# A change to a kernel

A Trainium2 kernel in raw Bass. Each change is traced through the code before it is run; then its result is given, and at the end why.

## The inputs

From the reference program:

~~~python
D_MODEL = 1024
BATCH = 1
SEQ = 256
DEPTH = 1
GLA_HEADS = 4
GLA_DK = 64
GLA_DV = 128
GLA_RANK = 16
GLA_TAU = 16.0
GLA_CHUNK = 64
MOBA_HEADS = 8
MOBA_HD = 64
MOBA_BLOCK = 256
MOBA_TOPK = 3
MOBA_QCHUNK = 64
ROPE_THETA = 10000.0
MIX_WIDTH = GLA_HEADS * GLA_DV + MOBA_HEADS * MOBA_HD
IN_SPLITS = (GLA_HEADS * GLA_DK, GLA_HEADS * GLA_DK, GLA_HEADS * GLA_DV, GLA_HEADS * GLA_DV,
             GLA_RANK, MOBA_HEADS * MOBA_HD, MOBA_HEADS * MOBA_HD, MOBA_HEADS * MOBA_HD)
IN_WIDTH = sum(IN_SPLITS)
PEER_HEADS = 8
PEER_NKEYS = 128
PEER_N = PEER_NKEYS * PEER_NKEYS
PEER_QDIM = 256
PEER_TOPK = 16
PEER_TOKCHUNK = 128
EPS = 1e-6
DEPTH_2 = 2
PLE_DIM = 256
BLOCK = 128
SB_HEADS = 8
SB_DIM = 64
SB_WIDTH = SB_HEADS * SB_DIM
HG_HEADS = 4
HG_DK = 128
HG_DV = 128
HG_QK = HG_HEADS * HG_DK
HG_V = HG_HEADS * HG_DV
HG_CHUNK = 64
AB_SPLITS = [SB_WIDTH] * 3 + [HG_QK] * 2 + [HG_V] * 2
AB_IN = sum(AB_SPLITS)
AB_OUT = SB_WIDTH + HG_V
SW_HEADS = 16
SW_KV_HEADS = 4
def setup_inputs(seed=0):
    out = dict(first_inputs(seed))
    for name, value in second_inputs(seed + 1).items():
        if name != "x":
            out[name + "_2"] = value
    return out
def setup_inputs(seed=0):
    import zlib
    import numpy as np
    out = dict(_drawn_inputs(seed))
    spreads = {}
    factors = {'gla_b_alpha': 2.838,
     'gla_out_norm_w': 4.944,
     'moba_q_norm_w': 8.0,
     'moba_k_norm_w': 8.0,
     'mix_scale': 5.554,
     'norm2_w': 25.589,
     'mix_norm_2': 3.925,
     'hg_out_norm_2': 7.07,
     'q_norm_2': 8.0,
     'k_norm_2': 8.0,
     'sinks_2': 64.0,
     'ffn_norm_2': 3.456,
     'ffn_conv_b_2': 3.612,
     'ple_norm_2': 64.0,
     'rel_bias_2': 4.992}
    for name, (base, spread) in spreads.items():
        noise = np.random.default_rng([zlib.crc32(name.encode()), seed]).standard_normal(out[name].shape)
        drawn = base * np.exp(spread * noise) if base else spread * noise
        out[name] = __import__('jax').numpy.asarray(drawn.astype(out[name].dtype))
    for name, factor in factors.items():
        out[name] = (out[name] * factor).astype(out[name].dtype)
    return out
~~~

## The kernel

This version passes the check below. Parts that the changes do not touch are left out, as marked.

~~~python
from contextlib import ExitStack
import numpy as np
import concourse.bass as bass
from concourse import mybir
F32 = mybir.dt.float32
F32R = mybir.dt.float32r
U32 = mybir.dt.uint32
ALU = mybir.AluOpType
ACT = mybir.ActivationFunctionType
AX = mybir.AxisListType.X
P = 128
D = 1024
S = 256
TT = S // P
KC = D // P
EPS = 1e-6
NEG = -1e30
GH, GDK, GDV, GRANK, CH = 4, 64, 128, 16, 64
HD = 64
PH, NKEYS, TOPK = 8, 128, 16
UNITS = TT * PH
SWH, SWKV, WIN, NBUCK = 16, 4, 128, 32
DFF = 2816
FT = DFF // P
LEVELS = [1, 2, 4, 8, 16, 32]
BANK = 512
PLAN = [("vecs", 1), ("norm0_0", 2), ("norm0_1", 2), ("win", 2), ("gr", 1), ("conv", 1), ("relb", 1),
        ("win_1", 1), ("alpha", 1), ("win_1b", 1), ("win_2", 2), ("gla_cum", 2), ("gla_dec", 1), ("win_3", 4), ("win_5", 1), ("gla_T", 2), ("mb_T", 4), ("win_5b", 1),
        ("mb_L0", 2), ("mb_L1", 4), ("gla_A", 2), ("mb_P0", 2), ("gla_U", 3), ("mb_O0", 1), ("mb_P1", 4), ("gla_O", 2), ("mb_O1", 1),
        ("mix0", 4), ("wout", 3), ("norm1_0", 2), ("wout_last", 1), ("subk", 1), ("norm1_1", 2), ("score_first", 1), ("subk_rest", 3),
        ("query_1", 1), ("query_0", 1), ("query_2", 1), ("score_1", 1), ("score_0", 1), ("query_3", 1), ("score_2", 1),
        ("query_4", 1), ("score_3", 1), ("query_5", 1), ("score_4", 1), ("query_6", 1), ("score_5", 1), ("query_7", 1),
        ("score_6", 1), ("score_7", 1),
        ("peer_0", 2), ("norm2_0", 2), ("peer_1", 2),
        ("norm2_1", 2), ("ab_0", 2), ("ab_1", 2), ("ab_2", 1), ("sb_T", 4), ("ab_2b", 1), ("sb_Z", 6), ("ab_3", 2),
        ("ab_4", 2), ("ab_5", 1), ("sb_C", 6), ("ab_5b", 1), ("ab_6", 1), ("hg_B", 2), ("hg_T", 4), ("ab_6b", 1), ("hg_suf", 2),
        ("sb_O", 2), ("hg_D", 2), ("hg_R3", 2), ("hg_L0", 2), ("hg_L1", 2), ("hg_R4", 2), ("hg_L2", 2), ("hg_U", 3), ("hg_L3", 2),
        ("hg_R5", 2), ("hg_L4", 2), ("hg_L5", 2),
        ("mix1", 2), ("hg_O", 2),
        ("mix1b", 2), ("about", 3), ("norm3_0", 2), ("about_last", 1), ("norm3_1", 2), ("up0", 2 * FT),
# ... lines 41 to 47 stand in the diff
         ("down1_0", 2), ("norm7_0", 2), ("down1_1", 2), ("pT1", 1), ("gate1_first", 1), ("norm7_1", 2), ("gate1_mid", 1),
         ("proj1_0", 2), ("gate1", 2), ("proj1_1", 2)]
J, N = {}, {}
_at = 0
for _name, _n in PLAN:
    J[_name], N[_name] = _at, _n
    _at += _n
END = {k: J[k] + N[k] for k in J}
def tile_job(name, n, t):
    if name == "win":
        if n in (1, 5):
            return (J[f"win_{n}"], J[f"win_{n}b"])[t]
        return t + (J["win"] if n == 0 else J["win_2"] if n == 2 else J["win_3"] + 2 * (n - 3))
    if name in ("wout", "about", "cout"):
        return J[name + "_last"] if n == t == 1 else J[name] + 2 * t + n
    if name == "ab":
        return J[f"ab_{n}b"] if t and f"ab_{n}b" in J else J[f"ab_{n}"] + t
    if name.startswith("gate"):
        return (J[name + "_first"], J[name + "_mid"], J[name], J[name] + 1)[2 * t + n]
    if n == 2:
        return J["c_2b"] if t else J["c_2"]
    return J[name + "_first"] if n == t == 0 else J[name] + 2 * n + t - 1
def query_job(m):
    return J[f"query_{m}"]
def score_job(m):
    return J[f"score_{m}"]
def shape_constants():
    i = np.arange(P)
    s, t = i[:, None], i[None, :]
    same = (s // CH) == (t // CH)
    cols, at = [], {}
    def put(name, a):
        at[name] = (sum(c.shape[1] for c in cols), a.shape[1])
        cols.append(a.astype(np.float32))
    put("ident", np.eye(P))
    put("cum", same & (s <= t))
    put("suf", same & (s > t))
    put("incl", s >= t)
    put("ones", np.ones((P, P)))
    put("before", s < t)
    put("before_add", np.where(s < t, 0.0, NEG))
    put("causal_add", np.concatenate([np.zeros((P, P)), np.where(t <= s, 0.0, NEG)], 1))
    half = HD // 2
    inv = (np.float32(10000.0) ** (-np.arange(half, dtype=np.float32) / np.float32(half))).astype(np.float32)
    pos = np.arange(S, dtype=np.float32).reshape(TT, P)
    ang = pos[:, :, None] * inv[None, None, :]
    put("cos", np.cos(ang).transpose(1, 0, 2).reshape(P, -1))
    put("sin", np.sin(ang).transpose(1, 0, 2).reshape(P, -1))
    put("head_rows", np.stack([(i // GDK) == (h % 2) for h in range(GH)], 1))
    put("chunk_rows", np.stack([(i // CH) == c for c in range(2)], 1))
    put("iota", np.tile(np.arange(TOPK), (P, 1)))
    small = np.concatenate(cols, 1)
    levels = []
    for half_block in LEVELS:
        b = 2 * half_block
        levels.append((s // b == t // b) & (s % b < half_block) & (t % b >= half_block))
    for half_block in LEVELS[3:]:
        b = 2 * half_block
        ref = t // b * b + half_block - 1
        levels.append(((ref < s) & (s <= t)) | ((t < s) & (s <= ref)))
    levels = np.concatenate(levels, 1).astype(np.float32)
    u = np.arange(3 * P)
    dist = 2 * WIN - 1 - u
    band = (dist >= 0) & (dist < WIN)
    exact = NBUCK // 2
    large = exact + (np.log(np.maximum(dist, exact) / exact) / np.log(WIN / exact) * (NBUCK - exact)).astype(np.int32)
    bucket = np.where(dist < exact, np.maximum(dist, 0), np.minimum(large, NBUCK - 1))
    onehot = ((np.arange(NBUCK)[:, None] == bucket[None, :]) & band[None, :]).astype(np.float32)
    outside = np.tile(np.where(band, 0.0, NEG), (SWH, 1)).astype(np.float32)
    return small, at, levels, onehot, outside
def build(nc, a, out, at):
    ctx = ExitStack()
    with ctx:
        sems = {}
        def sem(name):
            if name not in sems:
                sems[name] = ctx.enter_context(nc.semaphore(name))
            return sems[name]
        def sb(name, shape, dt=F32):
            return ctx.enter_context(nc.sbuf_tensor(name, shape, dt))
# ... lines 128 to 166 left out
        PS = ctx.enter_context(nc.psum_tensor("ps", [P, 8, BANK], F32))
# ... lines 168 to 288 left out
        pe_done, evac_done = sem("pe_done"), sem("evac_done")
# ... lines 290 to 327 left out
        PIECES += [x for n in range(2) for x in chunk("cout", n, ((3, 0), (1, 2))[n], a["c_w_out_2"][0], 512 * n)]
# ... lines 329 to 388 left out
        def _(sp):
# ... lines 390 to 495 left out
            for p in range(4):
                load("cout", p)
# ... lines 498 to 504 left out
        def _(pool):
            def split(name, n, first=0):
                w = pieces[name, n]
                pool.wait_ge(raw_loaded[w.r], w.landed)
                pool.wait_ge(hi_ready[w.h], w.count)
                for c0 in range(first, HALF, BANK):
                    c = slice(c0, c0 + BANK)
                    ins = pool.tensor_tensor(w.lo[:, c], w.raw[:, c], w.hi[:, c].bitcast(F32), ALU.subtract)
                ins.then_inc(lo_ready[w.h], 1)
# ... lines 514 to 610 left out
            for l in range(2):
# ... lines 612 to 633 left out
                if l == 0:
# ... lines 635 to 637 left out
                    split("cout", 0)
                    pool.wait_ge(evac_done, END["sw_O0"])
                    split("cout", 1)
                    pool.wait_ge(sem("att_max"), TT + 3)
                    split("cout", 2)
        @block.scalar
        def _(act):
# ... lines 645 to 704 left out
            def split(name, n):
                split_hi(act, act.copy, name, n)
# ... lines 707 to 990 left out
                    step(i, RING, None)
                step(UP_BODIES - 1, RING, ring[RING * UP_BODIES:])
                step(UP_BODIES, FT % RING, ring[RING * UP_BODIES + RING:])
                for n in range(RING, FP):
                    split(f"down{l}", n)
            def gate_sigmoid(l, n, t):
                j = tile_job(f"gate{l}", n, t)
                act.wait_ge(pe_done, j + 1)
                act.wait_ge(evac_done, j)
                act.wait_ge(sem("norm_rstd"), roots[4 + 3 * l, t])
                nc.scalar.activation(GATE[:, t, n * BANK:(n + 1) * BANK], PS[:, j % 8, :], ACT.Sigmoid,
                                     scale=root_col(t)).then_inc(evac_done, 1)
            def act_ple(l, k):
                sqrt_table()
                split(f"gate{l}", 0)
                norm_root(k, 0, added(J[f"down{l}_0"]), added(J[f"down{l}_0"] + 1))
                for p in range(1, 3):
                    split(f"gate{l}", p)
                norm_hi(k, 0)
                split(f"proj{l}", 0)
                norm_root(k, 1, added(J[f"down{l}_1"]), added(J[f"down{l}_1"] + 1))
                split(f"gate{l}", 3)
                gate_sigmoid(l, 0, 0)
                norm_hi(k, 1)
                gate_sigmoid(l, 1, 0)
                if l == 0:
                    sqrt_table()
                    norm_root(5, 0, (sem("ple_added"), 1), (sem("ple_added"), 2))
                gate_sigmoid(l, 0, 1)
                if l == 0:
                    for p in range(2):
                        split("c", p)
                gate_sigmoid(l, 1, 1)
                if l == 0:
                    norm_hi(5, 0)
                    split("c", 2)
                    sqrt_table()
                    norm_hi(5, 1)
                    norm_root(5, 1, (sem("ple_added"), 3), (sem("ple_added"), 4))
                    split("c", 3)
            act_ffn(0, 3, "about")
            act_ple(0, 4)
            def window_square(n, t):
                j = tile_job("c", n, t)
                act.wait_ge(pe_done, j + 1)
                act.wait_ge(sem("norm_rstd"), roots[5, t])
                nc.scalar.activation(WINDOW_SQUARES[n][t], PS[:, j % 8, 0:BANK if n else 256], ACT.Square,
                                     scale=root_col(t)).then_inc(sem("window_squares"), 1)
            def window_root(n, t):
                root(*window_stats(n, t)[::-1], HD)
            def window_columns(j, n, dst):
                for m in range(n):
                    act.wait_ge(pe_done, j + m + 1)
                    act.wait_ge(evac_done, j + m)
                    act.copy(dst[:, 2 * m:2 * m + 2, :],
                             PS[:, (j + m) % 8, :].rearrange("p (c t) -> p c t", c=2)).then_inc(evac_done, 1)
            def window_key_pairs(j):
                for m in range(2):
                    act.wait_ge(pe_done, j + m + 1)
                    act.wait_ge(evac_done, j + m)
                    act.copy(KT[:, 2 * m:2 * m + 2, :], PS[:, (j + m) % 8, :].rearrange("p (c t) -> p c t", c=2)).then_inc(evac_done, 1)
            for t in range(TT):
                window_square(0, t)
                window_root(0, t)
            for p in range(4, 6):
                split("c", p)
            for t in range(TT):
                window_square(1, t)
                window_root(1, t)
            window_key_pairs(J["sw_K"])
            window_columns(J["sw_Q0"], 2, QT[:, 0:4])
            window_square(2, 0)
            window_root(2, 0)
            split("cout", 0)
            window_square(2, 1)
            window_root(2, 1)
            split("cout", 1)
            exp_unit(0, sink=True)
            window_columns(J["sw_Q1"], 2, QT[:, 4:8])
            weights_out(J["sw_P0"], 0, 0)
# ... lines 1071 to 1080 stand in the diff
            act_ffn(1, 6, "cout")
            act_ple(1, 7)
        @block.vector
        def _(v):
            own, counts = [0], {}
            def step(ins, s=None, wait=True):
                s = s or "dve_chain"
                counts[s] = counts.get(s, 0) + 1
                ins.then_inc(sem(s), 1)
                if wait:
                    v.wait_ge(sem(s), counts[s])
            def bank(j):
                v.wait_ge(pe_done, j + 1)
                return PS[:, j % 8, :]
            def freed(ins, j, wait=False):
                ins.then_inc(evac_done, 1)
                if wait:
                    v.wait_ge(evac_done, j + 1)
            def bc(ap, n, axis=2):
                x = ap.unsqueeze(axis)
                shape = list(x.shape)
                shape[axis] = n
                return x.broadcast_to(shape)
            norm_no = [0]
            def reciprocal_root(dst, src):
                norm_no[0] += 1
                v.wait_ge(sem("root_done"), norm_no[0])
                step(nc.vector.reciprocal(dst, src))
            def transposed(j, n, dst, col=None):
                for m in range(n):
                    src = bank(j + m)[:, :].rearrange("p (c t) -> p c t", c=2)
                    d = dst[:, 2 * m:2 * m + 2, :]
                    if col is None:
                        freed(nc.vector.tensor_copy(d, src), j + m)
                    else:
                        freed(nc.vector.tensor_tensor(d, src, bc(VEC[:, col + 2 * m:col + 2 * m + 2], S), ALU.mult), j + m)
                v.wait_ge(evac_done, j + n)
            def key_pairs(j, n, dst):
                for m in range(n):
                    src = bank(j + m).rearrange("p (c t) -> p c t", c=2)
                    for par in range(2):
                        d = dst[:, 4 * m:4 * m + 4, :].rearrange("p (c h) t -> p c h t", h=2)[:, :, par, :]
                        ins = nc.vector.tensor_scalar(d, src, const("head_rows")[:, par:par + 1], None, ALU.mult)
                    freed(ins, j + m)
                v.wait_ge(evac_done, j + n)
            hi_no = [0]
            def x_lo(j, col=None, pairs=PAIRS):
                v.wait_ge(evac_done, j)
                for n, m in enumerate(pairs):
                    src = bank(j + n)
                    hi_no[0] += 1
                    v.wait_ge(sem("x_hi_ready"), hi_no[0])
                    if col is None:
                        ins = nc.vector.tensor_tensor(XLO[:, 2 * m:2 * m + 2, :], src.rearrange("p (c t) -> p c t", c=2),
                                                      XHI[:, 2 * m:2 * m + 2, :].bitcast(F32), ALU.subtract)
                    for c in range(0 if col is None else 2):
                        f = 2 * m + c
                        ins = nc.vector.scalar_tensor_tensor(out=XLO[:, f, :], in0=src[:, c * S:(c + 1) * S],
                                                             scalar=VEC[:, col + f:col + f + 1],
                                                             in1=XHI[:, f, :].bitcast(F32), op0=ALU.mult, op1=ALU.subtract)
                    freed(ins, j + n)
                v.wait_ge(evac_done, j + len(pairs))
            rstd_no, norm_hi_no = [0], [0]
            def norm_rstd(t):
                rstd_no[0] += 1
                v.wait_ge(sem("norm_root"), rstd_no[0])
                nc.vector.reciprocal(SS[:, 2 + t:3 + t], SS[:, 2 + t:3 + t]).then_inc(sem("norm_rstd"), 1)
            def norm_lo(k, t, parts=(0, 1)):
                v.wait_ge(evac_done, J[f"norm{k}_{t}"])
                for half in parts:
                    j = J[f"norm{k}_{t}"] + half
                    src = bank(j)
                    norm_hi_no[0] += 1
                    v.wait_ge(sem("norm_hi_ready"), norm_hi_no[0])
                    for c in range(4):
                        f = 4 * half + c
                        col = NORM_COL[k] + f
                        ins = nc.vector.scalar_tensor_tensor(out=XLO[:, f, t * P:(t + 1) * P], in0=src[:, c * P:(c + 1) * P],
                                                             scalar=VEC[:, col:col + 1],
                                                             in1=XHI[:, f, t * P:(t + 1) * P].bitcast(F32),
# ... lines 1161 to 1775 left out
            split_lo(v, "cout", 3)
            vec_ffn(1, 6, "cout")
            vec_ple(1, 7)
        @block.tensor
        def _(pe):
# ... lines 1781 to 1784 left out
            def spin(j, n, cols=S):
                b = bank(j)
                for _ in range(n):
                    pe.matmul(b[:, 0:cols], ident, C[:, 0:cols], start=True, stop=True)
# ... lines 1789 to 1844 left out
            def residual_dense(name, k, ready, behind=None, between=None, behind_norm=None, idle=0, early=None):
# ... lines 1846 to 1865 left out
                spin(J[f"norm{k}_1"], idle)
# ... lines 1867 to 1877 left out
            spin(J["win"], 14, P)
# ... lines 1879 to 1988 left out
            spin(J["mb_P0"], 2)
# ... lines 1990 to 1992 left out
            spin(J["mb_P1"], 3)
# ... lines 1994 to 1996 left out
            spin(J["mix0"], 1)
# ... lines 1998 to 2001 left out
            spin(J["wout"], 2)
# ... lines 2003 to 2089 left out
            spin(j, 8)
# ... lines 2091 to 2182 left out
            spin(J["hg_L0"], 4)
# ... lines 2184 to 2190 left out
            spin(J["hg_L4"], 4)
# ... lines 2192 to 2200 left out
            spin(J["about"], 3)
# ... lines 2202 to 2244 left out
                    up_tiles(i, RING)
                up_tiles(UP_BODIES, FT % RING)
                def down_tile(n, t):
                    pe.wait_ge(sem("hidden_ready"), FT * l + 2 * n + 2)
                    hi, lo = split_weights(f"down{l}", n, 2)
                    rows = slice(t * P, (t + 1) * P)
                    accs = [bank(J[f"down{l}_{t}"] + m) for m in range(2)]
                    for r in range(2):
                        c = 2 * n + r
                        for m in range(2):
                            cols = slice(m * BANK, (m + 1) * BANK)
                            ins = product(accs[m], (HHI[:, c, rows], HLO[:, c, rows]), (hi[:, r, cols], lo[:, r, cols]),
                                          c == 0, c == FT - 1)
                            if c == FT - 1:
                                ins.then_inc(pe_done, 1)
                    if t and n < FP - 1:
                        ins.then_inc(sem("down_used"), 1)
                for n in range(FP - 3):
                    for t in range(TT):
                        down_tile(n, t)
                for n in range(FP - 3, FP):
                    down_tile(n, 0)
                for n in range(FP - 3, FP - 1):
                    down_tile(n, 1)
                norm_T(ple, 0)
                down_tile(FP - 1, 1)
            def ple(l, k):
                pe.wait_ge(sem("p_loaded"), 16 + 16 * l)
                transposes(J[f"pT{l}"], [PIN[:, l, t, c * P:(c + 1) * P] for c in range(2) for t in range(TT)])
                dense_tile(f"gate{l}", 0, 0, normed(k, 0))
                norm_T(k, 1)
                dense_tile(f"gate{l}", 1, 0)
                def proj(t):
                    hi, lo = split_weights(f"proj{l}", 0, 2)
                    pe.wait_ge(evac_done, END[f"pT{l}"])
                    rows = slice(t * P, (t + 1) * P)
                    for m in range(2):
                        cols = slice(m * BANK, (m + 1) * BANK)
                        b = bank(J[f"proj{l}_{t}"] + m)
                        for c in range(2):
                            ins = product(b, (PHI[:, c, rows], PLO[:, c, rows]), (hi[:, c, cols], lo[:, c, cols]), c == 0, c == 1)
                        ins.then_inc(pe_done, 1)
                proj(0)
                dense_tile(f"gate{l}", 0, 1, normed(k, 1))
                dense_tile(f"gate{l}", 1, 1)
                if l == 0:
                    norm_T(5, 0)
                proj(1)
            ffn(0, 3, 4)
            ple(0, 4)
            dense_tile("c", 0, 0, normed(5, 0), lambda: norm_T(5, 1))
            dense_tile("c", 0, 1, normed(5, 1))
            dense_chunk("c", 1)
            pe.wait_ge(sem("keys_ready"), TT)
            for m in range(2):
                transposes(J["sw_K"] + m, [KDUP[:, t, 2 * m + c].rearrange("p d n -> p (d n)") for c in range(2) for t in range(TT)])
            def window_queries(block):
                pe.wait_ge(sem("queries_ready"), TT * (block + 1))
                qk_T(J[f"sw_Q{block}"], columns(proj_c, 512 * block, 4))
            def window_logits(u):
                t, g = u % 2, u // 2
                pe.wait_ge(evac_done, max(END["sw_K"], END[f"sw_Q{g}"]))
                logits(J[f"sw_L{u}"], t, lambda h: (8 * g + h) // 2, lambda h: (8 * g + h) // 4)
            def window_T(u):
                attention_T(TT + u, J[f"sw_P{u}"], u % 2)
            def window_out(u):
                g = u // 2
                attended(J[f"sw_P{u}"], J[f"sw_O{u}"], u % 2,
                         lambda k, h: proj_c[:, k, 1280 + ((8 * g + h) // 4) * HD:1280 + ((8 * g + h) // 4 + 1) * HD],
                         lambda b: window_weights(u, b)[:, 0, :])
            def window_mixed(g, j):
                pe.wait_ge(evac_done, END[f"sw_O{2 * g + 1}"])
                qk_T(j, columns_of_tiles(4 * g))
            def columns_of_tiles(c0):
                return [lambda t, c=c: XN[:, t, c * P:(c + 1) * P] for c in range(c0, c0 + 4)]
            dense_tile("c", 2, 0, between=lambda: window_queries(0))
            dense_tile("c", 2, 1)
            window_logits(0)
            window_logits(1)
            window_queries(1)
            spin(J["sw_P0"], 6)
            window_T(0)
            window_logits(2)
# ... lines 2328 to 2334 stand in the diff
            window_out(2)
            window_mixed(0, J["mix2"])
            window_out(3)
            residual_dense("cout", 6, (END["mix2"], END["mix2b"]), lambda: up_tokens(1, 0, 0),
                           lambda: window_mixed(1, J["mix2b"]), lambda: up_tokens(1, 1, 0))
            ffn(1, 6, 7)
            ple(1, 7)
_INS = ['x', 'norm1_w', 'w_in', 'gla_w_alpha', 'gla_b_alpha', 'gla_out_norm_w', 'moba_q_norm_w', 'moba_k_norm_w',
        'mix_scale', 'w_out', 'norm2_w', 'peer_w_query', 'peer_subkeys', 'peer_u', 'peer_v', 'p_2', 'mix_norm_2',
        'ab_w_in_2', 'hg_out_norm_2', 'ab_w_out_2', 'c_w_in_2', 'q_norm_2', 'k_norm_2', 'sinks_2',
        'rel_bias_2', 'c_w_out_2', 'ffn_norm_2', 'ffn_up_2', 'ffn_conv_2', 'ffn_conv_b_2', 'ffn_down_2',
        'ple_norm_2', 'ple_gate_2', 'ple_proj_2']
def kernel(**inputs):
    import numpy as _np
    import concourse.bacc as _bacc
    from concourse.bass_utils import run_bass_kernel_spmd as _run
    nc = _bacc.Bacc("TRN2", target_bir_lowering=False, num_devices=1)
    small, at, levels, onehot, outside = shape_constants()
    arrays, aps = {}, {}
    given = [(n, _np.ascontiguousarray(inputs[n])) for n in _INS]
    given += [("peer_uv", _np.concatenate([inputs["peer_u"][0], inputs["peer_v"][0]], 1))]
    given += [("c_small", small), ("c_levels", levels), ("c_onehot", onehot), ("c_outside", outside)]
    for name, arr in given:
        arrays[f"in_{name}"] = arr
        aps[name] = nc.dram_tensor(f"in_{name}", arr.shape, mybir.dt.from_np(arr.dtype), kind="ExternalInput").ap()
    out = nc.dram_tensor("out_0", (1, S, D), F32, kind="ExternalOutput").ap()
    build(nc, aps, out, at)
    r = _run(nc, [arrays], core_ids=[0])
    return r.results[0]["out_0"]
~~~

## The check

Each version is built for the chip and then run in the instruction-level simulator with its race detector on. The run must end, and the outputs must be finite and agree with the reference within bounds. A version can fail by a data race, a semaphore race, a deadlock, NaN or inf, wrong values, a read of memory that it has not written, or a refusal by the build. The simulator fills memory that was never written with NaN and refuses most reads of bytes that still belong to an earlier tile. The race detector takes semaphore waits and drains, with what follows from them, as order. Queue order serves between TensorE's matmuls and transposes, except in the row-tile case below; on another engine it does not order a compute instruction's write after an earlier compute instruction's read, whatever the distance. It also counts as data races, when nothing orders them, two engines on one PSUM bank and 32-partition quadrant, reads included; two matmuls from different row tiles of one tiling mode into one bank and quadrant; and two Pool instructions in which different Q7 cores both read or both write the same 16 partitions, the cores being counted from each operand's start partition. A wait on an engine's compute instruction covers its earlier compute instructions. Most reads of SBUF or PSUM bytes last written under another tensor's name are refused, padding included.

## Change 1, to the kernel above

~~~diff
--- before.py
+++ after.py
@@ -41,7 +41,7 @@
         ("down0_0", 2), ("norm4_0", 2), ("down0_1", 2), ("pT0", 1), ("gate0_first", 1), ("norm4_1", 2), ("gate0_mid", 1),
         ("proj0_0", 2), ("gate0", 2), ("norm5_0", 2), ("proj0_1", 2),
         ("norm5_1", 2), ("c_first", 1), ("c", 3), ("sw_K", 2), ("sw_Q0", 2), ("c_2", 1), ("c_2b", 1),
-        ("sw_L0", 2), ("sw_L1", 4), ("sw_Q1", 2), ("sw_P0", 2), ("sw_L2", 2), ("sw_O0", 1), ("sw_P1", 4), ("sw_L3", 4),
+        ("sw_L0", 2), ("sw_L1", 4), ("sw_Q1", 2), ("sw_P0", 2), ("sw_L2", 2), ("sw_P1", 4), ("sw_O0", 1), ("sw_L3", 4),
         ("sw_O1", 1), ("sw_P2", 2), ("sw_P3", 4), ("sw_O2", 1), ("mix2", 2), ("sw_O3", 1), ("mix2b", 2)]
 SW_UNITS = 4
 PLAN += [("cout", 3), ("norm6_0", 2), ("cout_last", 1), ("norm6_1", 2), ("up1", 2 * FT),
@@ -1071,10 +1071,10 @@
             exp_unit(1, sink=True)
             weights_out(J["sw_P1"], 1, 1)
             exp_unit(0, sink=True)
+            split("cout", 2)
             exp_unit(1, sink=True)
             weights_out(J["sw_P2"], 0, 2)
             weights_out(J["sw_P3"], 1, 3)
-            split("cout", 2)
             x_hi(J["mix2"], jobs=(0, 1))
             split("cout", 3)
             x_hi(J["mix2b"] - 2, jobs=(2, 3))
@@ -2328,7 +2328,6 @@
             window_out(0)
             window_T(1)
             window_logits(3)
-            spin(J["sw_O1"], 3)
             window_out(1)
             window_T(2)
             window_T(3)
~~~

### Trace

1. Hunks in order.
 - PLAN: `("sw_P1", 4)` moves ahead of `("sw_O0", 1)`. This renumbers five jobs, so it changes their `j % 8` banks and the `pe_done`/`evac_done` values waited for. The total stays the same.
 - Scalar stream: `split("cout", 2)` moves from after `weights_out(J["sw_P3"], 1, 3)` to between two `exp_unit` calls. It touches one raw/hi weight slot and `hi_ready`.
 - Tensor stream: `spin(J["sw_O1"], 3)` is removed. It covered one PSUM bank, with dummy matmuls and no increment.

2. Numbers for the PLAN hunk. Let b be the job right after `sw_L2`.
 - Before: O0 = b, P1 = b+1..b+4, L3 = b+5..b+8, O1 = b+9.
 - After: P1 = b..b+3, O0 = b+4, L3 = b+5..b+8, O1 = b+9.
 - Behind them, L2 = b-2, b-1; P0 = b-4, b-3; Q1 = b-6, b-5. Everything from L3 on keeps its number.

3. How a job number becomes a wait. Vector's `bank(j)` is `v.wait_ge(pe_done, j + 1)` followed by `PS[:, j % 8, :]`. Scalar's `window_columns` has `act.wait_ge(pe_done, j + m + 1)` and `act.wait_ge(evac_done, j + m)`. `pe_done` is thus a plain count, and the wait identifies job j only if the increment that brings it to j + 1 comes no earlier than job j's last matmul or transpose.

4. Does the TensorE stream follow the new order? The printed calls are `window_T(0)`, `window_logits(2)`, `window_out(0)`, `window_T(1)`, `window_logits(3)`, `window_out(1)`. That gives P0, L2, O0, P1, L3, O1. The old PLAN had exactly this order. The diff leaves these calls in place, so O0 is still issued before P1 although its number is now b+4.

5. Counts by hand. After L2, `pe_done` = b.
 - `window_out(0)` writes bank (b+4)%8 and raises the count to b+1.
 - The four transpose jobs of `window_T(1)` write banks b%8 to (b+3)%8 and raise it to b+2, b+3, b+4, b+5.
 - A consumer of P1's first job waits for b+1, which O0's increment meets. Its second job's b+2 is met by P1's first transpose job, and its last job's b+4 by the third. Each P1 wait is one job early.
 - From L3 on, the counts agree again: its first job reaches b+6, as required.

6. Can another wait hold the P1 reader back? `weights_out` is in left-out lines, but it receives `J["sw_P1"]`, and the printed evacuators use the pair in step 3. The `evac_done` wait at job b asks for L2 to be evacuated and says nothing about P1 being written. Scalar's own order puts `exp_unit(1)` before `weights_out(J["sw_P1"], 1, 1)`. That supplies input to the transposes but does not complete them. The copy out of bank b%8 can therefore run beside, or ahead of, TensorE's write there. The Trainium skill's PSUM page says that two engines on one bank and quadrant at once raise a collision, and that colliding reads return wrong data. The last P1 bank has the same gap: b+4 is reached while its own transposes are still to complete.

7. Could this stop instead of racing? O0's consumer waits for `pe_done` b+5, so all of P1 must be done. If it also orders itself by `evac_done` it needs b+4. P1 needs unit 1's exponentials; if Vector must supply something for unit 1 after evacuating O0, a cycle closes. Those Vector lines are left out, so a hang remains possible but is not shown. TensorE's reuse of bank (b+4)%8 follows P0's job b-4. `attended(J["sw_P0"], ...)` needs P0's evacuated weights, so that bank has a natural predecessor already drained.

8. `split("cout", 2)` moved earlier. Pool's matching call is already preceded by `pool.wait_ge(sem("att_max"), TT + 3)` and waits on `hi_ready[w.h]`. Scalar's order of cout pieces stays 0, 1, 2, 3. The slot waits are in the left-out `split_hi`; an earlier wait could hang only if the release depended on later Scalar work. The c projection's matmuls are issued before the attention section, so those releases do not depend on later exponentials. No fault is shown here.

9. Removed spin. It carried `bank(j)` for O1, job b+9, which `window_out(1)` obtains for itself through the same job number. The spin's matmuls had no `then_inc`, so counts are unaffected and only warm-up activity goes.

10. Weighing. The PLAN order no longer matches TensorE's issue order, and each P1 evacuation is released one job early. An unordered PSUM read against a transpose write is forecast as the first failure. A hang through the hidden Vector order ranks second, and wrong values would come only after the race.

Verdict before the run: it fails with a data race (chance of passing: 3 in 100).

### Result

The version failed with a data race.

~~~text
PsumBankConflict: PSUM bank conflict (core 0): Activation READ(ps) and the earlier PE WRITE(ps) both use PSUM bank 0, partitions 0-31, and nothing orders them: the earlier instruction is PE instruction #3661 and engine Activation is only synchronized with PE instructions through #3657.
Prior Instruction I-9531 :  PE Matmult out=[dt.float32@ps_set+384:[[4096, 128], [1, 128]]] in=[dt.float32@consts_set:[[1302, 128], [1, 128]], dt.float32@scratch_53_set+384:[[4096, 128], [1, 128]]] start_tensor_calc=True stop_tensor_calc=True is_transpose=True tile_size=(128, 128) tile_position=(0, 0)  update:S[pe_done]++1
Current Instruction I-2733 : ACT TensorCopy wait:S[evac_done]>=256 out=[dt.float32@proj_59_set:[[7168, 128], [1, 512]]] in=[dt.float32@ps_set:[[4096, 128], [1, 512]]]  update:S[evac_done]++1
~~~

## Trying a fix

Steps 4 to 6 found it: Activation's `evac_done>=256` makes b 256, bank 0, P1's first job. O0's `pe_done` increment satisfies its wait, leaving PE #3661 unordered. TensorE must issue P1 before O0; moving that call keeps the new PLAN order, as `window_T(3)` already precedes `window_out(2)`.

~~~diff
--- before.py
+++ after.py
@@ -2326,6 +2326,6 @@
             window_T(0)
             window_logits(2)
+            window_T(1)
             window_out(0)
-            window_T(1)
             window_logits(3)
             window_out(1)
~~~

TensorE then finishes P1 as jobs b to b+3 and O0 as b+4, so each `pe_done` wait names its own job. Units 0 and 1 now have both weight sets live before the first output, as units 2 and 3 already do. The risk is a left-out Vector step that unit 1 needs but that follows O0's evacuation, which would deadlock. A hidden slot wait of the moved split is a smaller risk. Passing is likely. Chance of passing: 79 in 100.

The patched version passed the check.

The run confirms that issuing `window_T(1)` before `window_out(0)` clears the conflict, and that the feared deadlocks did not appear in the simulator; the patched version was not run on a chip. It cures the fault and keeps the whole change. It gives up issuing unit 0's output matmuls ahead of unit 1's transposes. "TensorE must issue P1 before O0" holds for the new PLAN; restoring its two entries would also match the orders.

## Why change 1 failed

A job's number fixes both its bank (`j % 8`) and its `pe_done` threshold (`j + 1`), so, from the code, every such wait covers its own job only if the increment that brings `pe_done` to `j + 1` comes no earlier than that job's last matmul or transpose. Before the change `sw_O0` came ahead of `sw_P1` in PLAN as in the issue order, which protected these lines. A chip could be harmed too: an overlap in time raises `PSUM_COLLISION` and corrupts reads, and an early copy could take old contents (not run).

The trace in hindsight. The forecast was right, by the real cause; steps 4 and 5 decided it, and both hold. Step 6 rested on left-out `weights_out` lines; the message shows Activation reading the bank without waiting for P1's write, which settles that doubt. Steps 7 and 8 rested partly on left-out lines. The hang of step 7 was not reported, and the patched version, which completes P1 before O0, passed without one. The moved `split("cout", 2)` and the removed `spin(J["sw_O1"], 3)` stand in the patched version too, which bears out steps 8 and 9 for that order.

To carry over. When job numbers serve as thresholds on one completion counter, compare the job table with the producing engine's issue order whenever either is reordered, and work out which job's increment meets each affected wait.
